# A change to a kernel

A Trainium2 kernel in Tile. Each change is traced through the code before it is run; then its result is given, and at the end why.

## The inputs

From the reference program:

~~~python
D_MODEL = 1024
BATCH = 1
SEQ = 512
DEPTH = 2
DEC_BATCH = 8
DEC_SEQ = 4
PAST_LEN = 4096
PAGE_SIZE = 128
N_MIXERS = 2
N_CONV_LAYERS = (DEPTH + 1) // 2
N_RET_LAYERS = DEPTH // 2
CONV_WIDTH = 3
N_HEADS = 4
QK_DIM = D_MODEL
HEAD_DK = QK_DIM // N_HEADS
V_DIM = 2 * D_MODEL
HEAD_DV = V_DIM // N_HEADS
RET_IN = 2 * QK_DIM + 2 * V_DIM
CHUNK = 128
D_FF = -(-8 * D_MODEL // (3 * 256)) * 256
RMS_EPS = 1e-6
GN_EPS = 1e-6
ROPE_BASE = 10000.0
kernel_name = "hybrid_shortconv_retention_decode_step"
_drawn_inputs = setup_inputs
def setup_inputs(seed: int = 0) -> dict:
    key = jax.random.key(seed)
    ks = jax.random.split(key, 16)
    nrm = jax.random.normal
    D = D_MODEL
    return {
        "x_prompt": nrm(ks[0], (BATCH, SEQ, D), jnp.float32),
        "x_sample": nrm(ks[1], (DEC_BATCH, DEC_SEQ, D), jnp.float32),
        "state_conv": nrm(ks[2], (N_CONV_LAYERS, DEC_BATCH, CONV_WIDTH - 1, D), jnp.float32),
        "state_ret": 0.5 * nrm(ks[3], (N_RET_LAYERS, DEC_BATCH, N_HEADS, HEAD_DK, HEAD_DV), jnp.float32),
        "norm_mix": 1.0 + 0.02 * nrm(ks[4], (DEPTH, D), jnp.float32),
        "norm_ffn": 1.0 + 0.02 * nrm(ks[5], (DEPTH, D), jnp.float32),
        "conv_w_in": nrm(ks[6], (N_CONV_LAYERS, D, 3 * D), jnp.float32) * D ** -0.5,
        "conv_w": nrm(ks[7], (N_CONV_LAYERS, CONV_WIDTH, D), jnp.float32) * CONV_WIDTH ** -0.5,
        "conv_w_out": nrm(ks[8], (N_CONV_LAYERS, D, D), jnp.float32) * D ** -0.5,
        "ret_w_in": nrm(ks[9], (N_RET_LAYERS, D, RET_IN), jnp.float32) * D ** -0.5,
        "ret_gn": 1.0 + 0.02 * nrm(ks[10], (N_RET_LAYERS, V_DIM), jnp.float32),
        "ret_w_out": nrm(ks[11], (N_RET_LAYERS, V_DIM, D), jnp.float32) * V_DIM ** -0.5,
        "ffn_w_gate": nrm(ks[12], (DEPTH, D, D_FF), jnp.float32) * D ** -0.5,
        "ffn_w_up": nrm(ks[13], (DEPTH, D, D_FF), jnp.float32) * D ** -0.5,
        "ffn_w_down": nrm(ks[14], (DEPTH, D_FF, D), jnp.float32) * D_FF ** -0.5,
        "final_norm": 1.0 + 0.02 * nrm(ks[15], (D,), jnp.float32),
    }
def setup_inputs(seed=0):
    import zlib
    import numpy as np
    out = dict(_drawn_inputs(seed))
    spreads = {}
    factors = {'norm_ffn': 3.157, 'ret_gn': 7.439, 'final_norm': 2.848}
    for name, (base, spread) in spreads.items():
        noise = np.random.default_rng([zlib.crc32(name.encode()), seed]).standard_normal(out[name].shape)
        drawn = base * np.exp(spread * noise) if base else spread * noise
        out[name] = __import__('jax').numpy.asarray(drawn.astype(out[name].dtype))
    for name, factor in factors.items():
        out[name] = (out[name] * factor).astype(out[name].dtype)
    return out
~~~

## The kernel

This version passes the check below. Parts that the changes do not touch are left out, as marked.

~~~python
from contextlib import ExitStack
import concourse.bass as bass
import concourse.tile as tile
from concourse import mybir
from concourse._compat import with_exitstack
F32 = mybir.dt.float32
F32R = mybir.dt.float32r
AF = mybir.ActivationFunctionType
ALU = mybir.AluOpType
P = 128
D = 1024
KT = D // P
SEQ = 512
NB = 8
DS = 4
NS = NB * DS
T = SEQ + NS
HT = T // 2
NH = 4
DV = 512
FF = 2816
FJ = FF // P
HJ = FJ // 2
KP = KT // 2
GROUP = 3
PAST = 4096
EPS = 1e-6
NCONST = 512 + 32 + 2 * P + 4 * P + 2
NVEC = 80
LATE = 3
MADE = [0, 4, 3, 7, 1, 5, 2, 6]
def _gamma(h):
    return 1.0 - 2.0 ** (-5.0 - h)
@with_exitstack
def hybrid_decode_kernel(ctx: ExitStack, tc: tile.TileContext, a: dict, o: dict):
    nc = tc.nc
    const = ctx.enter_context(tc.tile_pool(name="const", bufs=1))
    resid = ctx.enter_context(tc.tile_pool(name="resid", bufs=1))
    wts = ctx.enter_context(tc.tile_pool(name="wts", bufs=3))
    uid = [0]
    def nm(s):
        uid[0] += 1
        return f"{s}_{uid[0]}"
    ps = [None]
    def psum():
        return ps[0].tile([P, 2, 512], F32, tag="mm", name=nm("mm"))
    def phase(stack, name, pairs):
        ps[0] = stack.enter_context(tc.tile_pool(name=name, bufs=pairs, space=bass.MemoryType.PSUM))
    cb = const.tile([P, NCONST], F32, tag="cb", name="cb")
# ... lines 50 to 54 left out
    vec = const.tile([P, NVEC], F32, tag="vec", name="vec")
    ones = const.tile([P, P], F32, tag="ones", name="ones")
    nc.vector.memset(ones, 1.0)
    expo = const.tile([P, 8], F32, tag="expo", name="expo")
    nc.vector.memset(expo, -0.5)
    def g_mix(layer, kt):
        return vec[:, layer * KT + kt : layer * KT + kt + 1]
    def g_ffn(layer, kt):
        return vec[:, 16 + layer * KT + kt : 16 + layer * KT + kt + 1]
    def w_cv(j, kt):
        return vec[:, 32 + j * KT + kt : 32 + j * KT + kt + 1]
    def g_ret(i):
        return vec[:, 56 + i : 57 + i]
    def g_fin(kt):
        return vec[:, 72 + kt : 73 + kt]
    x = [resid.tile([P, T], F32, tag=f"x{k}", name=f"x{k}") for k in range(KT)]
    xh = [resid.tile([P, T], F32R, tag=f"xh{k}", name=f"xh{k}") for k in range(KT)]
    xl = [resid.tile([P, T], F32R, tag=f"xl{k}", name=f"xl{k}") for k in range(KT)]
    sqacc = resid.tile([P, T], F32, tag="sqacc", name="sqacc")
    sqlast = resid.tile([P, T], F32, tag="sqlast", name="sqlast")
    R = resid.tile([P, 2, HT], F32, tag="R", name="R")
    rN = resid.tile([P, 6], F32, tag="rN", name="rN")
    last_load = [None]
    def parts2(n, pool=None, tags=("wh", "wl")):
        return [(pool or wts).tile([P, n], F32R, tag=t, name=nm(t)) for t in tags]
    def load_piece(src, n, parts=1):
        w = wts.tile([P, n], F32, tag="w", name=nm("w"))
        wh, wl = parts2(n)
        def load(i):
            c = slice(i * n // parts, (i + 1) * n // parts)
            last_load[0] = nc.sync.dma_start(w[:, c], src[:, c])
            split(wh[:, c], wl[:, c], w[:, c])
        if parts > 1:
            return wh, wl, load
        load(0)
        return wh, wl
    def mm3(out, lh, ll, rh, rl, start, stop):
        nc.tensor.matmul(out, lh, rh, start=start, stop=False)
        nc.tensor.matmul(out, lh, rl, start=False, stop=False)
        nc.tensor.matmul(out, ll, rh, start=False, stop=stop)
    def project(pt, wh, wl, off, ah, al, first=True, last=True, ks=None, hfs=(0, 1)):
        ks = list(ks or range(len(ah)))
        for k in ks:
            c = slice(off + k * P, off + (k + 1) * P)
            for i, (w, act) in enumerate(((wh, ah), (wh, al), (wl, ah))):
                for hf in hfs:
                    nc.tensor.matmul(
                        pt[:, hf, :HT],
                        w[:, c],
                        act[k][:, hf * HT : (hf + 1) * HT],
                        start=(first and k == ks[0] and i == 0),
                        stop=(last and k == ks[-1] and i == 2),
                    )
    def halves(t):
        return t.rearrange("p (a b) -> p a b", a=2)
    def split(dh, dl, src):
        nc.scalar.activation(dh, src, AF.Copy)
        nc.vector.tensor_sub(dl, src, dh.bitcast(F32))
    def split_x(kt, gain):
        nc.scalar.activation(xh[kt], x[kt], AF.Copy, scale=gain)
        nc.vector.scalar_tensor_tensor(
            xl[kt], x[kt], gain, xh[kt].bitcast(F32), op0=ALU.mult, op1=ALU.subtract
        )
    def square_sum(kt, pool, tag="sq", bufs=2, c=slice(0, T), first=0, last=KT - 1):
        if kt == first:
            nc.scalar.activation(sqacc[:, c], x[kt][:, c], AF.Square)
        elif kt == last:
            nc.scalar.activation(sqlast[:, c], x[kt][:, c], AF.Square)
        else:
            sq = pool.tile([P, T], F32, tag=tag, name=nm("sq"), bufs=bufs)
            nc.scalar.activation(sq[:, c], x[kt][:, c], AF.Square)
            nc.gpsimd.tensor_tensor(sqacc[:, c], sqacc[:, c], sq[:, c], op=ALU.add)
    def rsqrt(out, var, n):
        nc.vector.tensor_scalar_add(out, var, EPS)
        nc.gpsimd.tensor_tensor(out, out, expo[: out.shape[0], :n], op=ALU.pow)
    def rms_scale(sample=False):
        pt = psum()
        ms = pt[:, 0, 496:502]
        cols = [slice(tt * P, (tt + 1) * P) for tt in range(4)] + [slice(T - P, T), slice(SEQ, T)]
        for tt in range(6 if sample else 5):
            for w, sq in enumerate((sqacc, sqlast)):
                lhs = sq[:, cols[tt]]
                nc.tensor.matmul(
                    ms[: lhs.shape[1], tt : tt + 1], lhs, mean_w[:, 0:1], start=(w == 0), stop=(w == 1)
                )
        rsqrt(rN[:, :5], ms[:, :5], 5)
        if sample:
            rsqrt(rN[:NS, 5:6], ms[:NS, 5:6], 1)
        diag = sqlast
        for tt in range(4):
            nc.vector.tensor_scalar_mul(diag[:, tt * P : (tt + 1) * P], ident, rN[:, tt : tt + 1])
        nc.vector.tensor_scalar_mul(diag[:, SEQ:], ident[:, P - NS :], rN[:, 4:5])
        for hf in range(2):
            nc.tensor.matmul(
                pt[:, hf, :HT], ones, diag[:, hf * HT : (hf + 1) * HT], start=True, stop=True
            )
        nc.scalar.activation(R, pt[:, :, :HT], AF.Copy)
    last_residual = [None]
    def residual(kt, pt):
        last_residual[0] = nc.vector.tensor_add(halves(x[kt]), halves(x[kt]), pt[:, :, :HT])
    with ExitStack() as c0:
        phase(c0, "ps0", 4)
        tp = c0.enter_context(tc.tile_pool(name="cv", bufs=2))
        one = c0.enter_context(tc.tile_pool(name="cv1", bufs=1))
        fs = one.tile([P, KT, NB, 6], F32, tag="fs", name="fs")
        cs = one.tile([P, KT, 18], F32, tag="cs", name="cs")
        R2 = one.tile([P, 2, HT], F32, tag="R2", name="R2")
        yh = [one.tile([P, T], F32R, tag=f"yh{k}", name=f"yh{k}") for k in range(KT)]
        yl = [one.tile([P, T], F32R, tag=f"yl{k}", name=f"yl{k}") for k in range(KT)]
        st = one.tile([P, KT, NB, 2], F32, tag="st", name="st")
        def start():
            nc.sync.dma_start(vec, a["vec"])
            pieces = [load_piece(a["cvin"][j], KT * P, parts=2) for j in range(3)]
            for kt in range(KT):
                nc.sync.dma_start(x[kt], a["xT"][kt])
# ... lines 170 to 174 left out
            nc.sync.dma_start(st, a["st"])
            nc.gpsimd.tensor_copy(fs[:, :, :, 0:2], st)
            for kt in range(KT):
                square_sum(kt, tp)
            pts = [psum() for _ in range(3)]
            for kt in range(KT):
                for p, pt in zip(pieces, pts):
                    project(pt, p[0], p[1], 0, xh, xl, kt == 0, kt == KT - 1, ks=[kt])
            rms_scale()
            nc.vector.tensor_mul(R2, R, R)
            return pts
        for f in range(KT):
            if f == 0:
                pts = start()
            else:
                pts = []
                for j in range(3):
                    wh, wl = load_piece(a["cvin"][3 * f + j], KT * P)
                    pt = psum()
                    project(pt, wh, wl, 0, xh, xl)
                    pts.append(pt)
            pb, pc, ph = pts
            bR = tp.tile([P, 2, HT], F32, tag="bR", name=nm("bR"))
            nc.vector.tensor_mul(bR, pb[:, :, :HT], R)
            cR = tp.tile([P, 2, HT], F32, tag="cR", name=nm("cR"))
            nc.vector.tensor_mul(cR, pc[:, :, :HT], R2)
            u = tp.tile([P, 2 + T], F32, tag="u", name=nm("u"))
            nc.gpsimd.memset(u[:, 0:2], 0.0)
            nc.vector.tensor_mul(halves(u[:, 2:]), cR, ph[:, :, :HT])
            nc.gpsimd.tensor_copy(
                fs[:, f, :, 2:6], u[:, 2 + SEQ :].rearrange("p (b s) -> p b s", b=NB)
            )
            y = tp.tile([P, T], F32, tag="y", name=nm("y"))
# ... lines 208 to 210 left out
            for j in (1, 2):
                nc.vector.scalar_tensor_tensor(
                    y[:, :SEQ], u[:, j : j + SEQ], w_cv(j, f), y[:, :SEQ], op0=ALU.mult, op1=ALU.add
                )
                nc.vector.scalar_tensor_tensor(
                    ys, fs[:, f, :, j : j + 4], w_cv(j, f), ys, op0=ALU.mult, op1=ALU.add
                )
            nc.gpsimd.tensor_copy(cs[:, f, 0:2], u[:, SEQ : SEQ + 2])
            nc.gpsimd.tensor_copy(
                cs[:, f, 2:18].rearrange("p (b s) -> p b s", b=NB), fs[:, f, :, 4:6]
            )
            by = tp.tile([P, T], F32, tag="by", name=nm("by"))
            nc.vector.tensor_mul(by, y, bR.rearrange("p a b -> p (a b)"))
            split(yh[f], yl[f], by)
        nc.gpsimd.dma_start(o["conv"], cs)
        for n in range(KT):
            wh, wl = load_piece(a["cvout"][n], KT * P)
            pt = psum()
            project(pt, wh, wl, 0, yh, yl)
            residual(n, pt)
            split_x(n, g_ffn(0, n))
            square_sum(n, tp)
    def combine(f):
        nc.gpsimd.tensor_tensor(f[:, 4, :], f[:, 1, :], f[:, 0, :], op=ALU.subtract)
        nc.vector.tensor_sub(f[:, 5, :], f[:, 3, :], f[:, 4, :])
        nc.gpsimd.tensor_tensor(f[:, 1, :], f[:, 3, :], f[:, 1, :], op=ALU.subtract)
        nc.vector.tensor_sub(f[:, 6, :], f[:, 2, :], f[:, 5, :])
    def weights7(src1, src2, sw):
        n = KP * P
        w3, w1 = [wts.tile([P, 2 * n], F32, tag="w", name=nm("w")) for _ in range(2)]
        w2 = sw.tile([P, 2 * n], F32, tag="w2", name=nm("w2"))
        w4 = sw.tile([P, n], F32, tag="w4", name=nm("w4"))
        last_load[0] = nc.sync.dma_start(w3, src2)
        last_load[0] = nc.sync.dma_start(w1, src1)
        a11, a12, a21, a22 = w1[:, :n], w1[:, n:], w3[:, :n], w3[:, n:]
        s2, s1 = w2[:, :n], w2[:, n:]
        nc.gpsimd.tensor_tensor(s1, a21, a22, op=ALU.add)
        nc.vector.tensor_sub(s2, s1, a11)
        nc.gpsimd.tensor_tensor(a21, a11, a21, op=ALU.subtract)
        nc.vector.tensor_sub(w4, a12, s2)
        p1 = parts2(2 * n)
        split(*p1, w1)
        p2 = parts2(2 * n, sw, ("h2", "l2"))
        split(*p2, w2)
        p3 = parts2(2 * n)
        split(*p3, w3)
        p4 = parts2(n, sw, ("h4", "l4"))
        split(*p4, w4)
        def part(p, at):
            return [t[:, at * n : (at + 1) * n] for t in p]
        return {
            1: part(p1, 0), 2: part(p1, 1), 6: part(p2, 0), 5: part(p2, 1),
            7: part(p3, 0), 4: part(p3, 1), 3: part(p4, 0),
        }
    OPERAND = {1: 0, 2: 2, 3: 3, 4: 6, 5: 4, 6: 5, 7: 1}
    class Job:
        def __init__(self, srcs, oh, ol, sw, take):
            self.srcs, self.oh, self.ol, self.sw, self.take = srcs, oh, ol, sw, take
        def prepare(self):
            self.w = weights7(*self.srcs, self.sw)
        def product(self, out, which, first):
            wh, wl = self.w[which]
            at, n = OPERAND[which], len(self.oh)
            for k in range(n):
                c = slice(k * P, (k + 1) * P)
                for i, (w, b) in enumerate(((wh, self.oh), (wh, self.ol), (wl, self.oh))):
                    nc.tensor.matmul(
                        out, w[:, c], b[k][:, at, :],
                        start=(first and k == 0 and i == 0), stop=(k == n - 1 and i == 2),
                        skip_group_check=True,
                    )
        def begin(self):
            pt = psum()
            self.a, self.b = pt[:, 0, :HT], pt[:, 1, :HT]
            self.product(self.a, 1, True)
            self.take("u1", self.a)
        def middle(self):
            self.product(self.a, 6, False)
            self.take("u2", self.a)
            self.c = psum()[:, 0, :HT]
            self.product(self.c, 5, True)
            self.product(self.b, 2, True)
            self.take("c11", self.b)
            self.product(self.a, 7, False)
            self.take("u3", self.a)
            self.take("c22", self.c)
        def end(self):
            self.product(self.a, 4, False)
            self.take("c21", self.a)
            self.product(self.c, 3, False)
            self.take("c12", self.c)
    def run(jobs, after):
        jobs[0].prepare()
        jobs[0].begin()
        for i, job in enumerate(jobs):
            nxt = jobs[i + 1] if i + 1 < len(jobs) else None
            if nxt is not None:
                nxt.prepare()
            job.middle()
            if nxt is not None:
                nxt.begin()
            job.end()
            after(i)
    def summed(dst, finish):
        def take(what, src):
            d = dst()
            at = {"1": d[:, 0, :HT], "2": d[:, 0, HT:], "3": d[:, 1, HT:]}
            if what[0] == "u":
                nc.scalar.activation(at[what[1]], src, AF.Copy)
            elif what != "c21":
                d = at[{"c11": "1", "c12": "2", "c22": "3"}[what]]
                nc.vector.tensor_add(d, d, src)
            finish(what, src)
        return take
    def ffn(layer, next_gain):
        with ExitStack() as c1:
            if layer == 0:
                phase(c1, "ps1", 4)
            else:
                phase(ctx, "ps3", 4)
            tp = c1.enter_context(tc.tile_pool(name=f"ff{layer}", bufs=2))
            sw = c1.enter_context(tc.tile_pool(name=f"sw{layer}", bufs=1))
            one = c1.enter_context(tc.tile_pool(name=f"ffo{layer}", bufs=1))
            oh = [one.tile([P, 7, HT], F32R, tag=f"oh{i}", name=nm("oh")) for i in range(KP)]
            ol = [one.tile([P, 7, HT], F32R, tag=f"ol{i}", name=nm("ol")) for i in range(KP)]
            def hidden(m):
                s = m % KP
                return (xh[s], xh[s + KP]), (xl[s], xl[s + KP])
            def tail(m, g, u):
                hs, ls = hidden(m)
                for i in range(2):
                    split(hs[i], ls[i], u[:, i, :])
            def first_pair():
                pts, ks = [], list(range(KT))
                for q in range(2):
                    ws = [load_piece(a["ffgu"][layer, 2 * j + q], KT * P) for j in (0, HJ)]
                    pts += [psum() for _ in ws]
                    for part in (ks[:KP], ks[KP:]) if q == 0 else (ks,):
                        for (wh, wl), pt in zip(ws, pts[-2:]):
                            project(pt, wh, wl, 0, xh, xl, part[0] == ks[0], part[-1] == ks[-1], ks=part)
                    if q == 0:
                        rms_scale()
                g = tp.tile([P, 2, T], F32, tag="g", name=nm("g"))
                u = tp.tile([P, 2, T], F32, tag="u", name=nm("u"))
                for i in range(2):
                    nc.vector.tensor_mul(halves(g[:, i, :]), pts[i][:, :, :HT], R)
                    nc.scalar.activation(g[:, i, :], g[:, i, :], AF.Silu)
                for i in range(2):
                    nc.vector.tensor_mul(halves(u[:, i, :]), pts[2 + i][:, :, :HT], R)
                    nc.gpsimd.tensor_tensor(u[:, i, :], u[:, i, :], g[:, i, :], op=ALU.mult)
                tail(0, g, u)
            def gate_up(m):
                made = {}
                def tile2(tag):
                    if tag not in made:
                        made[tag] = tp.tile([P, 2, T], F32, tag=tag, name=nm(tag))
                    return made[tag]
                def gate(what, src):
                    g = tile2("g")
                    if what == "c21":
                        nc.scalar.activation(g[:, 1, :HT], src, AF.Silu)
                    elif what == "c22":
                        nc.scalar.activation(g[:, 1, HT:], g[:, 1, HT:], AF.Silu)
                    elif what == "c12":
                        nc.scalar.activation(g[:, 0, :], g[:, 0, :], AF.Silu)
                def up(what, src):
                    g, u = tile2("g"), tile2("u")
                    if what == "c21":
                        nc.vector.tensor_mul(u[:, 1, :HT], src, g[:, 1, :HT])
                    elif what == "c22":
                        nc.gpsimd.tensor_tensor(u[:, 1, HT:], u[:, 1, HT:], g[:, 1, HT:], op=ALU.mult)
                    elif what == "c12":
                        nc.gpsimd.tensor_tensor(u[:, 0, :], u[:, 0, :], g[:, 0, :], op=ALU.mult)
                        tail(m, g, u)
                return [
                    Job(
                        [a["ffgu"][layer, 2 * j + q] for j in (m, m + HJ)], oh, ol, sw,
                        summed(lambda tag="gu"[q]: tile2(tag), (gate, up)[q]),
                    )
                    for q in range(2)
                ]
            def group_acts(ms):
                hl = [hidden(m) for m in ms]
                return [h[i] for i in range(2) for h, _ in hl], [l[i] for i in range(2) for _, l in hl]
            def group_weights(n, ms):
                c = slice(ms[0] * P, (ms[-1] + 1) * P)
                w = wts.tile([P, 2, len(ms) * P], F32, tag="w", name=nm("w"))
                for i in range(2):
                    last_load[0] = nc.sync.dma_start(w[:, i, :], a["ffdn"][layer, i * KT + n][:, c])
                wh, wl = parts2(2 * len(ms) * P)
                split(wh, wl, w.rearrange("p a b -> p (a b)"))
                return wh, wl
            def down(ms, order):
                ah, al = group_acts(ms)
                held = {m % KP for m in ms}
                for n in order:
                    wh, wl = group_weights(n, ms)
                    pt = psum()
                    project(pt, wh, wl, 0, ah, al)
                    residual(n, pt)
                    if ms[-1] == HJ - 1:
                        if next_gain is not None and n % KP not in held:
                            split_x(n, next_gain(n))
                        square_sum(n, tp, "g", 2, first=order[0], last=made_in[-1])
                if next_gain is not None and ms[-1] == HJ - 1:
                    for n in order:
                        if n % KP in held:
                            split_x(n, next_gain(n))
            made_in = MADE if layer == 0 else list(range(KT))
            first_pair()
            groups = [list(range(m, min(m + GROUP, HJ))) for m in range(0, HJ, GROUP)]
            jobs = [job for m in range(1, HJ) for job in gate_up(m)]
            def after(i):
                m = i // 2 + 1
                if i % 2 and m % GROUP == 0:
                    down(groups[m // GROUP - 1], range(KT))
            for k in range(KP):
                f = one.tile([P, 7, HT], F32, tag="f", name=nm("f"))
                for i in range(2):
                    nc.vector.scalar_tensor_tensor(
                        f[:, 2 * i : 2 * i + 2, :], halves(x[k + i * KP]), g_ffn(layer, k + i * KP), R,
                        op0=ALU.mult, op1=ALU.mult,
                    )
                combine(f)
                split(oh[k], ol[k], f)
            run(jobs, after)
            last = groups[-1]
            late = LATE if layer == 1 else 0
            down(last, made_in[: KT - late])
            if layer == 1:
                final(last, group_acts(last), group_weights, one, tp)
    def final(ms, acts, group_weights, one, tp):
        ah, al = acts
        ws = [group_weights(n, ms) for n in range(KT - LATE, KT)]
        y6 = one.tile([P, 7, HT], F32, tag="f", name="y6")
        y2 = tp.tile([P, 2, HT], F32, tag="u", name="y2")
        for hf in range(2):
            c = slice(hf * HT, (hf + 1) * HT)
            for n in range(KT - LATE, KT):
                wh, wl = ws[n - KT + LATE]
                pt = psum()
                project(pt, wh, wl, 0, ah, al, hfs=(hf,))
                nc.vector.tensor_add(x[n][:, c], x[n][:, c], pt[:, hf, :HT])
                square_sum(n, tp, "g", 2, c=c)
        for hf in range(2):
            c = slice(hf * HT, (hf + 1) * HT)
            pt = psum()
            mq = pt[:, 0, 496:499]
            for i, at in enumerate((0, P, HT - P)):
                for w, sq in enumerate((sqacc, sqlast)):
                    cols = slice(hf * HT + at, hf * HT + at + P)
                    nc.tensor.matmul(
                        mq[:, i : i + 1], sq[:, cols], mean_w[:, 0:1], start=(w == 0), stop=(w == 1)
                    )
            rsqrt(rN[:, :3], mq, 3)
            diag = sqacc[:, c]
            for i in range(2):
                nc.vector.tensor_scalar_mul(diag[:, i * P : (i + 1) * P], ident, rN[:, i : i + 1])
            nc.vector.tensor_scalar_mul(diag[:, 2 * P :], ident[:, 3 * P - HT :], rN[:, 2:3])
            nc.tensor.matmul(pt[:, 0, :HT], ones, diag, start=True, stop=True)
            nc.scalar.activation(R[:, hf, :], pt[:, 0, :HT], AF.Copy)
            y = [y6[:, kt, :] if kt < 6 else y2[:, kt - 6, :] for kt in range(KT)]
            for kt in range(KT):
                if kt in (1, 3):
                    nc.scalar.activation(y[kt], x[kt][:, c], AF.Copy, scale=g_fin(kt))
                    nc.gpsimd.tensor_tensor(y[kt], y[kt], R[:, hf, :], op=ALU.mult)
                else:
                    nc.vector.scalar_tensor_tensor(
                        y[kt], x[kt][:, c], g_fin(kt), pt[:, 0, :HT], op0=ALU.mult, op1=ALU.mult
                    )
            for i in range(4):
                q = nc.sync if i % 2 else nc.scalar
                q.dma_start(o["yT"][hf][:, 2 * i : 2 * i + 2], y6[:, 2 * i : 2 * i + 2, :] if i < 3 else y2)
    ffn(0, lambda kt: g_mix(1, kt))
    with ExitStack() as c2:
        phase(c2, "ps2", 2)
        p1 = c2.enter_context(tc.tile_pool(name="ps2s", bufs=4, space=bass.MemoryType.PSUM))
        def bank():
            return p1.tile([P, 512], F32, tag="sm", name=nm("sm"))
        tp = c2.enter_context(tc.tile_pool(name="rt", bufs=2))
        one = c2.enter_context(tc.tile_pool(name="rt1", bufs=1))
        sp = c2.enter_context(tc.tile_pool(name="st", bufs=8))
        cos = one.tile([P, T], F32, tag="cos", name="cos")
        sin = one.tile([P, T], F32, tag="sin", name="sin")
# ... lines 495 to 497 left out
        qm = one.tile([P, 2, 4, 2, 8], F32, tag="qm", name="qm")
        scp = one.tile([P, P], F32R, tag="scp", name="scp")
        nc.gpsimd.memset(scp.bitcast(F32), 0.0)
        nc.gpsimd.memset(qm, 0.0)
        places = one.tile([NS, 4, P], F32R, tag="places", name="places")
        with tc.issue_after(last_residual[0].ins):
            nc.vector.tensor_copy(places, cb[:NS, 800 : 800 + 4 * P].rearrange("p (w c) -> p w c", w=4))
        def grouped(t):
            return t.rearrange("p (g c) -> p g c", g=4)
        def placed(out, hi, lo, w):
            nc.tensor.matmul(out, places[:, 2 * w, :], hi, start=True, stop=False)
            nc.tensor.matmul(out, places[:, 2 * w + 1, :], lo, start=False, stop=True)
        rms_scale(True)
        def token_tiles(tt):
            return slice(tt * P, (tt + 1) * P)
        def qk_start(h):
            st = {}
            gt = tp.tile([P, 2, T], F32, tag="gt", name=nm("gt"), bufs=1)
            nc.sync.dma_start(gt, a["gtab"][h])
            nc.vector.tensor_mul(halves(gt[:, 0, :]), halves(gt[:, 0, :]), R)
            nc.vector.tensor_mul(halves(gt[:, 1, :]), halves(gt[:, 1, :]), R)
            st["gt"] = gt
            st["rot"] = [
                tp.tile([P, 2, T], F32, tag=f"rot{w}", name=nm("rot"), bufs=1) for w in range(2)
            ]
            return st
        def qk_project(h, st, which, dt):
            wh, wl = load_piece(a["rtqk"][h, which * 2 + dt], KT * P)
            pt = psum()
            project(pt, wh, wl, 0, xh, xl, ks=MADE if h == 0 else None)
            r = st["rot"][which]
            nc.vector.tensor_mul(halves(r[:, dt, :]), pt[:, :, :HT], halves(st["gt"][:, which, :]))
            if dt == 0:
                return
            t0 = tp.tile([P, T], F32, tag="rt0", name=nm("rt0"), bufs=1)
            t1 = tp.tile([P, T], F32, tag="rt1", name=nm("rt1"), bufs=1)
            nc.vector.tensor_mul(t1, r[:, 0, :], sin)
            nc.vector.tensor_mul(r[:, 0, :], r[:, 0, :], cos)
            nc.gpsimd.tensor_tensor(t0, r[:, 1, :], sin, op=ALU.mult)
            nc.gpsimd.tensor_tensor(r[:, 1, :], r[:, 1, :], cos, op=ALU.mult)
            nc.vector.tensor_sub(r[:, 0, :], r[:, 0, :], t0)
            nc.vector.tensor_add(r[:, 1, :], r[:, 1, :], t1)
        def qk_split(h, st, which):
            r = st["rot"][which]
            th = tp.tile([P, 2, SEQ], F32R, tag=f"qkh{which}", name=nm("qkh"), bufs=1)
            tl = tp.tile([P, 2, SEQ], F32R, tag=f"qkl{which}", name=nm("qkl"), bufs=1)
            split(th, tl, r[:, :, :SEQ])
            st["qk"[which]] = (th, tl)
        def value(h, st):
            pv = [bank() for _ in range(4)]
            pvs = psum()
            for c in range(4):
                wh, wl = load_piece(a["rtv"][h, c], 2 * DV)
                for k2 in range(2):
                    kt = 2 * c + k2
                    cw = slice(k2 * DV, (k2 + 1) * DV)
                    for tt in range(5):
                        ts_ = token_tiles(tt) if tt < 4 else slice(SEQ, T)
                        out = pv[tt] if tt < 4 else pvs[:NS, 0, :]
                        nc.tensor.matmul(out, xh[kt][:, ts_], wh[:, cw], start=(kt == 0), stop=False)
                        nc.tensor.matmul(out, xh[kt][:, ts_], wl[:, cw], start=False, stop=False)
                        nc.tensor.matmul(out, xl[kt][:, ts_], wh[:, cw], start=False, stop=(kt == KT - 1))
                if c == 1:
                    qk_split(h, st, 1)
# ... lines 562 to 570 left out
            v2 = tp.tile([NS, 2, DV], F32R, tag="v2", name=nm("v2"), bufs=1)
            nc.scalar.activation(v2[:, 0, :], pvs[:NS, 0, :], AF.Copy, scale=rN[:NS, 5:6])
            nc.vector.scalar_tensor_tensor(
                v2[:, 1, :], pvs[:NS, 0, :], rN[:NS, 5:6], v2[:, 0, :].bitcast(F32),
                op0=ALU.mult, op1=ALU.subtract,
            )
            vh = tp.tile([P, 4, DV], F32R, tag="vyh", name=nm("vh"), bufs=1)
            vl = tp.tile([P, 4, DV], F32R, tag="vyl", name=nm("vl"), bufs=1)
            for tt in range(4):
                nc.scalar.activation(vh[:, tt, :], pv[tt], AF.Copy, scale=rN[:, tt : tt + 1])
                nc.vector.scalar_tensor_tensor(
                    vl[:, tt, :], pv[tt], rN[:, tt : tt + 1], vh[:, tt, :].bitcast(F32),
                    op0=ALU.mult, op1=ALU.subtract,
                )
            st["v"] = (vh, vl, v2)
        def keys(h, st):
# ... lines 587 to 595 left out
            knh = tp.tile([P, 2, 512], F32R, tag=th, name=nm("knh"), bufs=1)
            knl = tp.tile([P, 2, 512], F32R, tag=tl, name=nm("knl"), bufs=1)
# ... lines 598 to 601 left out
            k2 = tp.tile([NS, 2, 2 * P], F32R, tag="k2", name=nm("k2"), bufs=1)
            split(k2[:, 0, :], k2[:, 1, :], pt[:NS, 0, : 2 * P])
            st["kn"] = (knh, knl, k2)
        def state(h, st):
# ... lines 606 to 615 left out
            for dt in range(2):
                so = sp.tile([P, DV], F32, tag="S", name=nm("so"))
                nc.scalar.activation(so, pt[:, dt, :], AF.Copy)
                nc.sync.dma_start(o["retp"][h, dt], so)
        def sample_operands(h, st):
            k2, v2 = st["kn"][2], st["v"][2]
            pt = psum()
            placed(pt[:, 0, :], v2[:, 0, :], v2[:, 1, :], 0)
            placed(pt[:, 1, : 2 * P], k2[:, 0, :], k2[:, 1, :], 1)
            vs = tp.tile([P, DV], F32R, tag="vs", name=nm("vs"), bufs=1)
            nc.scalar.activation(vs, pt[:, 0, :], AF.Copy)
            kns = tp.tile([P, 2, 2 * P], F32R, tag="kns", name=nm("kns"), bufs=1)
            for r in range(2):
                nc.vector.tensor_scalar_mul(kns[:, r, :], pt[:, 1, : 2 * P], mask_r[:, r : r + 1])
            st["vs"], st["kns"] = vs, kns
        def gate_project(h, st, n):
            if n == 0:
                st["gate"] = tp.tile([P, 4, T], F32, tag="gate", name=nm("gate"), bufs=1)
            wh, wl = load_piece(a["rtg"][h, n], KT * P)
            pt = psum()
            project(pt, wh, wl, 0, xh, xl)
            g = halves(st["gate"][:, n, :])
            nc.vector.tensor_mul(g, pt[:, :, :HT], R)
            nc.scalar.activation(g, g, AF.Silu)
            nc.gpsimd.tensor_scalar_mul(g, g, g_ret(h * 4 + n))
        def scores(h, st, jt):
            if jt == 0:
                st["sh"] = tp.tile([P, 1280], F32R, tag="skh", name=nm("sh"), bufs=1)
                st["sl"] = tp.tile([P, 1280], F32R, tag="skl", name=nm("sl"), bufs=1)
# ... lines 645 to 656 left out
            sf = tp.tile([P, n], F32, tag="sf", name=nm("sf"), bufs=1)
            nc.vector.tensor_mul(sf, pt[:, :n], mask_p[:, :n])
            split(st["sh"][:, at : at + n], st["sl"][:, at : at + n], sf)
        def normalized(src):
            bst = tp.tile([P, 6], F32, tag="bst", name=nm("bst"))
            mv = tp.tile([P, 2], F32, tag="mv", name=nm("mv"))
            rs = tp.tile([P, 1], F32, tag="rs", name=nm("rs"))
            nc.vector.bn_stats(bst, src)
            nc.vector.bn_aggr(mv, bst)
            rsqrt(rs, mv[:, 1:2], 1)
            yn = tp.tile([P, DV], F32, tag="yn", name=nm("yn"), bufs=2)
            nc.vector.tensor_scalar(yn, src, mv[:, 0:1], rs, op0=ALU.subtract, op1=ALU.mult)
            return yn
        def inner(h, st, it):
            vh, vl, _ = st["v"]
            pt = bank()
            for jt in range(it + 1):
                at = jt * SEQ - P * (jt * (jt - 1) // 2) + (it - jt) * P
                c = slice(at, at + P)
                mm3(pt, st["sh"][:, c], st["sl"][:, c], vh[:, jt, :], vl[:, jt, :], jt == 0, jt == it)
            return normalized(pt)
        def gated(h, st, yn, it):
            pt = bank()
            for n in range(4):
                nc.tensor.transpose(pt[:, token_tiles(n)], yn[:, token_tiles(n)], ident)
            if it < 4:
                gs = st["gate"][:, :, token_tiles(it)]
                nc.vector.tensor_mul(gs, gs, pt.rearrange("p (n t) -> p n t", n=4))
            else:
                gs = st["gate"][:, :, SEQ:].rearrange("p n (g c) -> p n g c", g=4)
                ys = pt.rearrange("p (n g c) -> p n g c", n=4, g=4)[:, :, :, 0:8]
                nc.vector.tensor_mul(gs, gs, ys)
        def sample_scores(h, st):
# ... lines 690 to 695 left out
            ss = tp.tile([NS, NS], F32, tag="ss", name=nm("ss"), bufs=1)
            nc.vector.tensor_mul(ss, pt[:NS, 0, :NS], mask_s[:NS])
            s2 = tp.tile([NS, 2, NS], F32R, tag="s2", name=nm("s2"), bufs=1)
# ... lines 699 to 701 left out
        def sample_states(h, st, r, dt):
# ... lines 703 to 707 left out
            for g in range(4):
                s = sp.tile([P, DV], F32, tag="S", name=nm("S"))
# ... lines 710 to 724 left out
        def out_project(h, st):
            yhh = tp.tile([P, 4, T], F32R, tag="vyh", name=nm("yh"), bufs=1)
            yll = tp.tile([P, 4, T], F32R, tag="vyl", name=nm("yl"), bufs=1)
# ... lines 728 to 774 left out
        for kt in range(KT):
# ... lines 776 to 778 left out
def _tables(np):
    half = P
    inv = np.power(np.float32(10000.0), -np.arange(half, dtype=np.float32) / np.float32(half)).astype(np.float32)
    pos = np.concatenate([np.arange(SEQ), np.tile(PAST + np.arange(DS), NB)]).astype(np.float32)
    ang = (inv[:, None] * pos[None, :]).astype(np.float32).astype(np.float64)
    rope = np.stack([np.cos(ang), np.sin(ang)]).astype(np.float32)
    tp, ts = np.arange(SEQ), np.tile(np.arange(DS), NB)
# ... lines 786 to 800 left out
    for w, at in enumerate(((0, 2), (1,), (0, 1), (2,))):
# ... lines 802 to 805 left out
def kernel(**inputs):
# ... lines 807 to 812 left out
    def pieces(m, kt):
        k, n = m.shape
        return m.reshape(kt, P, n // P, P).transpose(2, 1, 0, 3).reshape(n // P, P, kt * P)
    def tiles(v):
        return v.reshape(-1, P).T
# ... lines 818 to 820 left out
    gu = np.stack(
        [
            np.stack([pieces(w["ffn_w_gate"][l], KT), pieces(w["ffn_w_up"][l], KT)], axis=1).reshape(2 * FJ, P, D)
            for l in range(2)
        ]
    )
# ... lines 827 to 860 left out
    for name, v in ins.items():
        v = np.ascontiguousarray(v)
        arrays[f"in_{name}_dram"] = v
        a[name] = nc.dram_tensor(f"in_{name}_dram", v.shape, f32, kind="ExternalInput").ap()
    for name, shape in outs.items():
        o[name] = nc.dram_tensor(f"out_{name}_dram", shape, f32, kind="ExternalOutput").ap()
# ... lines 867 to 883 left out
~~~

## The check

Each version is built for the chip and then run in the instruction-level simulator with its race detector on. The run must end, and the outputs must be finite and agree with the reference within bounds. A version can fail by a data race, a semaphore race, a deadlock, NaN or inf, wrong values, a read of memory that it has not written, or a refusal by the build. The simulator fills memory that was never written with NaN and refuses most reads of bytes that still belong to an earlier tile. Tile gives a tile its slot at its first write; tiles of one tag take their slots in the order in which the code first writes them, while other ready work may be reordered; a deadlock over slots is found when the kernel is built.

## Change 1, to the kernel above

~~~diff
--- before.py
+++ after.py
@@ -23,6 +23,7 @@
 HJ = FJ // 2
 KP = KT // 2
 GROUP = 3
+WHOLE = 2
 PAST = 4096
 EPS = 1e-6
 NCONST = 512 + 32 + 2 * P + 4 * P + 2
@@ -77,9 +78,13 @@
     last_load = [None]
     def parts2(n, pool=None, tags=("wh", "wl")):
         return [(pool or wts).tile([P, n], F32R, tag=t, name=nm(t)) for t in tags]
-    def load_piece(src, n, parts=1):
-        w = wts.tile([P, n], F32, tag="w", name=nm("w"))
-        wh, wl = parts2(n)
+    def load_piece(src, n, parts=1, sw=None):
+        if sw is None:
+            w = wts.tile([P, n], F32, tag="w", name=nm("w"))
+            wh, wl = parts2(n)
+        else:
+            w = sw.tile([P, n], F32, tag="w2", name=nm("w2"))
+            wh, wl = parts2(n, sw, ("h2", "l2"))
         def load(i):
             c = slice(i * n // parts, (i + 1) * n // parts)
             last_load[0] = nc.sync.dma_start(w[:, c], src[:, c])
@@ -127,7 +132,7 @@
     def rsqrt(out, var, n):
         nc.vector.tensor_scalar_add(out, var, EPS)
         nc.gpsimd.tensor_tensor(out, out, expo[: out.shape[0], :n], op=ALU.pow)
-    def rms_scale(sample=False):
+    def rms_scale(sample=False, behind=None):
         pt = psum()
         ms = pt[:, 0, 496:502]
         cols = [slice(tt * P, (tt + 1) * P) for tt in range(4)] + [slice(T - P, T), slice(SEQ, T)]
@@ -144,6 +149,8 @@
         for tt in range(4):
             nc.vector.tensor_scalar_mul(diag[:, tt * P : (tt + 1) * P], ident, rN[:, tt : tt + 1])
         nc.vector.tensor_scalar_mul(diag[:, SEQ:], ident[:, P - NS :], rN[:, 4:5])
+        if behind is not None:
+            behind()
         for hf in range(2):
             nc.tensor.matmul(
                 pt[:, hf, :HT], ones, diag[:, hf * HT : (hf + 1) * HT], start=True, stop=True
@@ -230,11 +237,13 @@
             residual(n, pt)
             split_x(n, g_ffn(0, n))
             square_sum(n, tp)
-    def combine(f):
-        nc.gpsimd.tensor_tensor(f[:, 4, :], f[:, 1, :], f[:, 0, :], op=ALU.subtract)
-        nc.vector.tensor_sub(f[:, 5, :], f[:, 3, :], f[:, 4, :])
-        nc.gpsimd.tensor_tensor(f[:, 1, :], f[:, 3, :], f[:, 1, :], op=ALU.subtract)
-        nc.vector.tensor_sub(f[:, 6, :], f[:, 2, :], f[:, 5, :])
+    def operands(f, oh, ol):
+        nc.vector.tensor_sub(f[:, 4, :], f[:, 1, :], f[:, 0, :])
+        nc.vector.tensor_sub(f[:, 1, :], f[:, 3, :], f[:, 1, :])
+        split(oh[:, 0:5, :], ol[:, 0:5, :], f)
+        nc.vector.tensor_sub(f[:, 0, :], f[:, 3, :], f[:, 4, :])
+        nc.vector.tensor_sub(f[:, 1, :], f[:, 2, :], f[:, 0, :])
+        split(oh[:, 5:7, :], ol[:, 5:7, :], f[:, 0:2, :])
     def weights7(src1, src2, sw):
         n = KP * P
         w3, w1 = [wts.tile([P, 2 * n], F32, tag="w", name=nm("w")) for _ in range(2)]
@@ -328,7 +337,8 @@
                 phase(c1, "ps1", 4)
             else:
                 phase(ctx, "ps3", 4)
-            tp = c1.enter_context(tc.tile_pool(name=f"ff{layer}", bufs=2))
+            tp = c1.enter_context(tc.tile_pool(name=f"ff{layer}", bufs=3))
+            fp = c1.enter_context(tc.tile_pool(name=f"ffp{layer}", bufs=2))
             sw = c1.enter_context(tc.tile_pool(name=f"sw{layer}", bufs=1))
             one = c1.enter_context(tc.tile_pool(name=f"ffo{layer}", bufs=1))
             oh = [one.tile([P, 7, HT], F32R, tag=f"oh{i}", name=nm("oh")) for i in range(KP)]
@@ -340,30 +350,48 @@
                 hs, ls = hidden(m)
                 for i in range(2):
                     split(hs[i], ls[i], u[:, i, :])
-            def first_pair():
-                pts, ks = [], list(range(KT))
-                for q in range(2):
-                    ws = [load_piece(a["ffgu"][layer, 2 * j + q], KT * P) for j in (0, HJ)]
-                    pts += [psum() for _ in ws]
-                    for part in (ks[:KP], ks[KP:]) if q == 0 else (ks,):
-                        for (wh, wl), pt in zip(ws, pts[-2:]):
-                            project(pt, wh, wl, 0, xh, xl, part[0] == ks[0], part[-1] == ks[-1], ks=part)
-                    if q == 0:
-                        rms_scale()
-                g = tp.tile([P, 2, T], F32, tag="g", name=nm("g"))
-                u = tp.tile([P, 2, T], F32, tag="u", name=nm("u"))
+            def operand(k):
+                f = fp.tile([P, 5, HT], F32, tag="f", name=nm("f"))
                 for i in range(2):
-                    nc.vector.tensor_mul(halves(g[:, i, :]), pts[i][:, :, :HT], R)
-                    nc.scalar.activation(g[:, i, :], g[:, i, :], AF.Silu)
-                for i in range(2):
-                    nc.vector.tensor_mul(halves(u[:, i, :]), pts[2 + i][:, :, :HT], R)
-                    nc.gpsimd.tensor_tensor(u[:, i, :], u[:, i, :], g[:, i, :], op=ALU.mult)
-                tail(0, g, u)
+                    nc.vector.scalar_tensor_tensor(
+                        f[:, 2 * i : 2 * i + 2, :], halves(x[k + i * KP]), g_ffn(layer, k + i * KP), R,
+                        op0=ALU.mult, op1=ALU.mult,
+                    )
+                operands(f, oh[k], ol[k])
+            def whole_pairs():
+                ks, us = list(range(KT)), []
+                for m in range(WHOLE):
+                    gu, pts = [], []
+                    for q in range(2):
+                        ws = [
+                            load_piece(a["ffgu"][layer, 2 * j + q], KT * P, sw=sw if q and j >= HJ else None)
+                            for j in (m, m + HJ)
+                        ]
+                        pts.append([psum() for _ in ws])
+                        for part in (ks[:KP], ks[KP:]) if m + q == 0 else (ks,):
+                            for (wh, wl), pt in zip(ws, pts[q]):
+                                project(pt, wh, wl, 0, xh, xl, part[0] == ks[0], part[-1] == ks[-1], ks=part)
+                        if m + q == 1:
+                            rms_scale()
+                    for q in range(2):
+                        d = tp.tile([P, 2, T], F32, tag="gu", name=nm("gu"))
+                        gu.append(d)
+                        for i in range(2):
+                            nc.vector.tensor_mul(halves(d[:, i, :]), pts[q][i][:, :, :HT], R)
+                            if q == 0:
+                                nc.scalar.activation(d[:, i, :], d[:, i, :], AF.Silu)
+                            else:
+                                nc.gpsimd.tensor_tensor(d[:, i, :], d[:, i, :], gu[0][:, i, :], op=ALU.mult)
+                    us.append(gu[1])
+                    for k in range(2 * m, KP if m == WHOLE - 1 else 2 * m + 2):
+                        operand(k)
+                for m in range(WHOLE):
+                    tail(m, None, us[m])
             def gate_up(m):
                 made = {}
                 def tile2(tag):
                     if tag not in made:
-                        made[tag] = tp.tile([P, 2, T], F32, tag=tag, name=nm(tag))
+                        made[tag] = tp.tile([P, 2, T], F32, tag="gu", name=nm(tag))
                     return made[tag]
                 def gate(what, src):
                     g = tile2("g")
@@ -411,39 +439,30 @@
                     if ms[-1] == HJ - 1:
                         if next_gain is not None and n % KP not in held:
                             split_x(n, next_gain(n))
-                        square_sum(n, tp, "g", 2, first=order[0], last=made_in[-1])
+                        square_sum(n, tp, "gu", 3, first=order[0], last=made_in[-1])
                 if next_gain is not None and ms[-1] == HJ - 1:
                     for n in order:
                         if n % KP in held:
                             split_x(n, next_gain(n))
             made_in = MADE if layer == 0 else list(range(KT))
-            first_pair()
+            whole_pairs()
             groups = [list(range(m, min(m + GROUP, HJ))) for m in range(0, HJ, GROUP)]
-            jobs = [job for m in range(1, HJ) for job in gate_up(m)]
+            jobs = [job for m in range(WHOLE, HJ) for job in gate_up(m)]
             def after(i):
-                m = i // 2 + 1
+                m = i // 2 + WHOLE
                 if i % 2 and m % GROUP == 0:
                     down(groups[m // GROUP - 1], range(KT))
-            for k in range(KP):
-                f = one.tile([P, 7, HT], F32, tag="f", name=nm("f"))
-                for i in range(2):
-                    nc.vector.scalar_tensor_tensor(
-                        f[:, 2 * i : 2 * i + 2, :], halves(x[k + i * KP]), g_ffn(layer, k + i * KP), R,
-                        op0=ALU.mult, op1=ALU.mult,
-                    )
-                combine(f)
-                split(oh[k], ol[k], f)
             run(jobs, after)
             last = groups[-1]
             late = LATE if layer == 1 else 0
             down(last, made_in[: KT - late])
             if layer == 1:
-                final(last, group_acts(last), group_weights, one, tp)
-    def final(ms, acts, group_weights, one, tp):
+                final(last, group_acts(last), group_weights, fp, tp)
+    def final(ms, acts, group_weights, fp, tp):
         ah, al = acts
         ws = [group_weights(n, ms) for n in range(KT - LATE, KT)]
-        y6 = one.tile([P, 7, HT], F32, tag="f", name="y6")
-        y2 = tp.tile([P, 2, HT], F32, tag="u", name="y2")
+        ya = fp.tile([P, 4, HT], F32, tag="f", name="ya")
+        yb = tp.tile([P, 4, HT], F32, tag="gu", name="yb")
         for hf in range(2):
             c = slice(hf * HT, (hf + 1) * HT)
             for n in range(KT - LATE, KT):
@@ -451,7 +470,7 @@
                 pt = psum()
                 project(pt, wh, wl, 0, ah, al, hfs=(hf,))
                 nc.vector.tensor_add(x[n][:, c], x[n][:, c], pt[:, hf, :HT])
-                square_sum(n, tp, "g", 2, c=c)
+                square_sum(n, tp, "gu", 3, c=c)
         for hf in range(2):
             c = slice(hf * HT, (hf + 1) * HT)
             pt = psum()
@@ -469,7 +488,7 @@
             nc.vector.tensor_scalar_mul(diag[:, 2 * P :], ident[:, 3 * P - HT :], rN[:, 2:3])
             nc.tensor.matmul(pt[:, 0, :HT], ones, diag, start=True, stop=True)
             nc.scalar.activation(R[:, hf, :], pt[:, 0, :HT], AF.Copy)
-            y = [y6[:, kt, :] if kt < 6 else y2[:, kt - 6, :] for kt in range(KT)]
+            y = [(ya, yb)[kt // 4][:, kt % 4, :] for kt in range(KT)]
             for kt in range(KT):
                 if kt in (1, 3):
                     nc.scalar.activation(y[kt], x[kt][:, c], AF.Copy, scale=g_fin(kt))
@@ -480,7 +499,7 @@
                     )
             for i in range(4):
                 q = nc.sync if i % 2 else nc.scalar
-                q.dma_start(o["yT"][hf][:, 2 * i : 2 * i + 2], y6[:, 2 * i : 2 * i + 2, :] if i < 3 else y2)
+                q.dma_start(o["yT"][hf][:, 2 * i : 2 * i + 2], (ya, yb)[i // 2][:, i % 2 * 2 : i % 2 * 2 + 2, :])
     ffn(0, lambda kt: g_mix(1, kt))
     with ExitStack() as c2:
         phase(c2, "ps2", 2)
~~~

### Trace

1. Hunks in diff order.
   - Constant `WHOLE = 2`.
   - `load_piece` gains `sw`, using tags `w2`, `h2`, `l2`.
   - `rms_scale` gains `behind`, default None.
   - `combine` becomes `operands(f, oh, ol)`, with `f` cut from 7 to 5 slots and split in two parts.
   - Pool `ff` goes to bufs 3; new pool `fp` has bufs 2 and tag `f`.
   - `first_pair` becomes `operand` plus `whole_pairs`, touching PSUM tag `mm`, R, `gu`, `oh`/`ol`, `xh`/`xl`, `sqacc`/`sqlast`.
   - `gate_up` takes both tiles from tag `gu`; `square_sum` uses `gu` with 3.
   - Jobs start at `WHOLE`, and `after` shifts.
   - `final` uses `ya` and `yb` instead of `y6` and `y2`.

2. `load_piece` with `sw`: n = 1024, so `w2`, `h2` and `l2` are 4096 bytes each. `weights7` asks for `2 * n` = 2·4·128 = 1024 elements under the same tags, so no tag grows. The DMA writes `w`, `split` writes both parts, and `project` reads them. The next use of the single slot follows those readers, which do not need the later tile. Closed for this buffer.

3. Is there room? Per partition, the old `g` and `u` took 2·2·4352 = 17408 bytes and `f` 7·272·4 = 7616, in all 25024. The new `gu` takes 3·4352 = 13056 and `f` 2·5440 = 10880, in all 23936. `yb` is 4·272·4 = 4352, equal to a `gu` tile; `ya` is 4352, below 5440. The total shrinks.

4. Are the seven operands still the same?
   - Old: f4 = f1−f0, f5 = f3−f4, f1 = f3−f1, f6 = f2−f5.
   - New: f4 = f1−f0, f1 = f3−f1, then slots 0 to 4 are split.
   - Afterwards f0 = f3−f4, which is old f5, and f1 = f2−f0, which is old f6; these go to `oh[:, 5:7, :]`.
   - The first `split` reads f0 and f1 before they are overwritten in program order, and Tile tracks that write after read.
   - All five slots are written first: `scalar_tensor_tensor` fills 0 to 3 and the subtraction fills 4.
   - VectorE and ScalarE touch only SBUF here. Values agree.

5. Now `whole_pairs` and PSUM. `psum()` gives `[P, 2, 512]` F32, 4096 bytes, two 2 KiB banks. `phase(c1, "ps1", 4)` gives four slots, all eight banks. First trip, m = 0:
   - q = 0: `pts.append([psum() for _ in ws])` makes two tiles, and `project` writes both. Slots 0 and 1.
   - q = 1: two more, slots 2 and 3.
   - Then `if m + q == 1: rms_scale()` holds, as 0 + 1 = 1.
   - `rms_scale` begins with `pt = psum()`, the fifth tile; its first write is the matmul into `ms`.

   The fifth tile needs one of four slots. Can any of the four be freed first?

6. The only readers of the four are `nc.vector.tensor_mul(halves(d[:, i, :]), pts[q][i][:, :, :HT], R)`, in the second `for q` loop, after `rms_scale` in the code. Each reads R. This R is the one written by `nc.scalar.activation(R, pt[:, :, :HT], AF.Copy)` inside that `rms_scale`, from the fifth tile. Reordering cannot let the multiplications run first, since R is a real read after write.

7. Could a leftover tile or another pool break the circle? The `ps0` pool is closed, and in `ps1` these are the first five tiles of tag `mm`. R from the conv layer does exist, but the dependency follows program order to the newer write. So the circle is: `ms` matmul waits for slot 0, slot 0 waits for `tensor_mul`, `tensor_mul` waits for R, and R waits for the matmuls into the tile of `ms`. Nothing outside it increments or frees anything.

8. The count is checked against the old code. `first_pair` called `rms_scale` after q = 0, with two tiles held: the third was the scale's. q = 1 took the fourth, and the fifth reused the scale's slot once R had been copied. That copy needed none of the held tiles. `start` held three plus the scale's, four in all. Only the new placement makes four held plus one.

9. The condition also matches m = 1, q = 0, since 1 + 0 = 1. By then `diag = sqlast` has been filled with the scaled identity, yet `rms_scale` again uses `sqlast` as a matmul operand alongside `sqacc`. That second R would be computed from a sum missing the last square tile, giving finite wrong scales. This is a value fault, but it lies behind the first call.

10. The remaining places.
    - `tail` runs after both m trips, so `xh`/`xl` 0, 4, 1 and 5 are overwritten only after every `project` reads them.
    - `operand(k)` covers 0, 1 at m = 0 and 2, 3 at m = 1, so `oh` is complete before `run`.
    - Jobs cover m = 2 to 10. `after(3)` gives m = 3 and group 0; i = 9 gives m = 6; i = 15 gives m = 9; the last group is 9, 10. Every group is called.
    - `gu` tiles: two `us` are held, with the silu tile of m = 1 in the third slot. At m = 1 the silu tile takes slot 2, and the up tile takes the slot of m = 0's silu, already consumed. This closes.

11. In `final`, `ya` holds kt 0 to 3 and `yb` holds 4 to 7. The DMA slices for i = 0..3 are `ya` 0:2, `ya` 2:4, `yb` 0:2, `yb` 2:4, matching `2 * i : 2 * i + 2`. The layouts agree. In the `hf` = 1 pass, writes wait for the first pass's DMAs through Tile. No fault there.

12. Weighing. The slot circle of steps 5 to 7 is certain on every schedule, occurs in layer 0, and a deadlock over slots is found while the kernel is built. The repeated `rms_scale` of step 9 would give wrong values but cannot be reached first. The forecast is a deadlock over PSUM slots of tag `mm`, at the first `rms_scale` in `whole_pairs`.

Verdict before the run: it deadlocks (chance of passing: 2 in 100).

### Result

The version deadlocked.

~~~text
DeadlockException: Deadlock detected!
Tile wh_236_2769 (needed by I-2771, InstActivation from kernel.py::116) is waiting for a slot of tag 'wh' of pool 'wts' (bufs=3); all of that tag's slots are held by wh_212_2479, wh_215_2485, wh_221_2610.
Tile w_247_2801 (needed by I-2805, InstDMACopy from kernel.py::253) is waiting for a slot of tag 'w' of pool 'wts' (bufs=3); all of that tag's slots are held by w_232_2759, w_233_2760, w_246_2800.
Tile mm_206_2425 (needed by I-2426, InstMatmult from kernel.py::142) is waiting for a slot of tag 'mm' of pool 'ps1' (bufs=4); all of that tag's slots are held by mm_196_2217, mm_197_2218, mm_204_2327, mm_205_2328.
Tile w2_248_2802 (needed by I-2806, InstTensorTensor from kernel.py::256) is waiting for a slot of tag 'w2' of pool 'sw0' (bufs=1); all of that tag's slots are held by w2_234_2761.
Tile h2_238_2773 (needed by I-2775, InstActivation from kernel.py::116) is waiting for a slot of tag 'h2' of pool 'sw0' (bufs=1); all of that tag's slots are held by h2_224_2616.
If the tiles on a line above must be live at the same time, raise bufs= for their tag or give some of them another tag.
  line 886, in kernel: with _tile.TileContext(nc) as tc:
~~~

## Trying a fix

Steps 5 to 7 found it: mm_206_2425, the tile of rms_scale, waits in ps1 (bufs=4) while mm_196_2217, mm_197_2218, mm_204_2327 and mm_205_2328 wait for its R. Step 9's repeat has the same source, `if m + q == 1:`; the call must come once, after two tiles.

~~~diff
--- before.py
+++ after.py
@@ -372,5 +372,5 @@
                             for (wh, wl), pt in zip(ws, pts[q]):
                                 project(pt, wh, wl, 0, xh, xl, part[0] == ks[0], part[-1] == ks[-1], ks=part)
-                        if m + q == 1:
+                        if m + q == 0:
                             rms_scale()
                     for q in range(2):
~~~

The sum is 0 only at m = 0, q = 0, so rms_scale runs once, with two mm tiles held and its own as the third. The next pair takes the fourth slot and the scale's slot, free once R is copied. In gu, two held up tiles and one silu tile fill three slots. The wh and h2 waits should clear behind the projections. The remaining risk is a fault in the reordered operands or jobs that the deadlock hid; none shows in the count. Chance of passing: 90 in 100.

The patched version passed the check.

The patched version builds, so the slot circle is gone; it was not run on a chip. The patch cures the fault. The fifth `mm` tile now waits for the copy into R, because it takes the slot of the scale's tile, as it did in `first_pair`. It gives up the call after all four tiles of the first trip, where the change had put it. The same edit removes the repeat at m = 1, which no run tested alone. The parameter `behind` stays unused.

## Why change 1 failed

The rule is in the code and the message: a tag has `bufs` slots, and a slot is freed only after its readers. A call that takes a slot of its own must therefore find one that is free or can be freed without its result. Before the change, `first_pair` was protected by `if q == 0`, with two tiles held at the call.

On a chip. The build stops while the instructions are being ordered, so no program exists and nothing reaches a chip.

The trace in hindsight. The forecast was right, by the real cause. Steps 5 to 7 decided it, and they hold.

Step 9's second fault, a repeated `rms_scale` at m = 1, q = 0 over an overwritten `sqlast`, follows from the code but was not run. The patched version does not have it, because `m + q == 0` is true once. The operand rewrite of step 4, the `gu` rotation of step 10 and the output tiles of step 11 stand in the patched version, which passed, so the check found no fault in them together.

To carry over. When a call that takes its own tile of a tag moves, count the tiles of that tag still unread at the call. If they fill all `bufs` slots, ask whether the readers of every one of them need the value the call produces.
